# A change to a kernel

A Trainium2 kernel in raw Bass. Each change is traced through the code before it is run; then its result is given, and at the end why.

## The inputs

From the reference program:

~~~python
D_MODEL = 1024
BATCH = 1
SEQ = 256
DEPTH = 2
HEAD_DIM = 64
ATTN_WIDTH = D_MODEL // 2
N_Q_HEADS = ATTN_WIDTH // HEAD_DIM
N_KV_HEADS = 2
GQA_GROUP = N_Q_HEADS // N_KV_HEADS
KV_WIDTH = N_KV_HEADS * HEAD_DIM
WINDOW = 128
BLOCK = 128
N_BUCKETS = 32
MAX_DISTANCE = 128
SSM_GROUP_CH = 16
SSM_WIDTH = D_MODEL // 2
SSM_GROUPS = SSM_WIDTH // SSM_GROUP_CH
SSM_STATE = 64
DT_MIN = 1e-3
DT_MAX = 1e-1
N_BRANCHES = 2
IN_COLS = ATTN_WIDTH + 2 * KV_WIDTH + SSM_WIDTH + N_BRANCHES * D_MODEL
D_FF = 2816
N_EXPERTS = 8
TOP_K = 2
D_FF_EXPERT = 3584
N_DENSE = (DEPTH + 1) // 2
N_MOE = DEPTH // 2
PLE_DIM = 256
DEEPNORM_ALPHA = (2 * DEPTH) ** 0.25
DEEPNORM_BETA = (8 * DEPTH) ** -0.25
LN_EPS = 1e-5
NEG_INF = -1e30
kernel_name = "hybrid_swa_s5_moe_deepnorm"
~~~

The reference program's inputs, by name, type and shape:

~~~text
x: float32 [1, 256, 1024]
p: float32 [2, 1, 256, 256]
rel_bias: float32 [32, 8]
w_in: float32 [2, 1024, 3328]
attn_sinks: float32 [2, 8]
ssm_lambda_re: float32 [2, 32, 64]
ssm_lambda_im: float32 [2, 32, 64]
ssm_log_dt: float32 [2, 32]
ssm_b_re: float32 [2, 32, 64, 16]
ssm_b_im: float32 [2, 32, 64, 16]
ssm_c_re: float32 [2, 32, 16, 64]
ssm_c_im: float32 [2, 32, 16, 64]
ssm_d: float32 [2, 512]
w_glu: float32 [2, 512, 512]
b_glu: float32 [2, 512]
w_branch_attn: float32 [2, 512, 1024]
w_branch_ssm: float32 [2, 512, 1024]
w_out: float32 [2, 1024, 1024]
ln1_g: float32 [2, 1024]
ln1_b: float32 [2, 1024]
ffn_w_gate_up: float32 [1, 1024, 5632]
ffn_w_down: float32 [1, 2816, 1024]
moe_router: float32 [1, 1024, 8]
moe_w_gate_up: float32 [1, 8, 1024, 7168]
moe_w_down: float32 [1, 8, 3584, 1024]
ple_w_proj: float32 [2, 256, 1024]
ple_w_gate: float32 [2, 1024, 1024]
ln2_g: float32 [2, 1024]
ln2_b: float32 [2, 1024]
~~~

## The kernel

This version passes the check below. Parts that the changes do not touch are left out, as marked.

~~~python
from contextlib import ExitStack
import numpy as np
import concourse.bass as bass
from concourse import mybir
F32 = mybir.dt.float32
F32R = mybir.dt.float32r
I32 = mybir.dt.int32
U32 = mybir.dt.uint32
ALU = mybir.AluOpType
ACT = mybir.ActivationFunctionType
AX = mybir.AxisListType.X
P = 128
D = 1024
SEQ = 256
DEPTH = 2
KD = D // P
NB = SEQ // P
HEADS, HD, BUCKETS = 8, 64, 32
AW = 512
KA = AW // P
SG, SCH, SST = 32, 16, 64
CL = 4
NC = SEQ // CL
ST = SG * SST // P
DFF, DFE, NE, PLE = 2816, 3584, 8, 256
# ... lines 26 to 31 left out
FSTEPS = DFF // 256
ESTEPS = DFE // 512
PLAIN_UNITS = 22
DENSE_UNITS = 27
FFN_UNITS = 3 * FSTEPS
# ... lines 37 to 63 left out
def program(nc, x, xT_in, pT_in, relb, hot_in, const_in, sinks, lre_in, lim_in, ldt_in, bc_in,
# ... lines 65 to 67 left out
    with ctx:
        BASE, END = 16512, 229344
        top = [0]
        def place(name, shape, dt=F32, at=None):
# ... lines 72 to 77 left out
        def sem(name):
            return ctx.enter_context(nc.semaphore(name))
# ... lines 80 to 84 left out
        small = place("small", [P, 48, 32])
        pT = place("pT", [P, 2, SEQ])
        xT_at = top[0]
        xT = place("xT", [P, KD, SEQ])
# ... lines 89 to 99 left out
        def overlay(name, shape, dt=F32):
# ... lines 101 to 130 left out
        ident, iota = cst[:, 0:P], cst[:, P:2 * P]
# ... lines 132 to 144 left out
        gth = cut(16 * SEQ, 16, reset=0)
        qT = cut(4 * SEQ, 4)
        kT = cut(2 * SEQ, 2)
# ... lines 148 to 153 left out
        vw = cut(4 * 512, 4)
        cpow = cut(2 * ST * CL * 32, 2).rearrange("p r (a t c) -> p r a t c", a=ST, t=CL)
# ... lines 156 to 158 left out
        gin = cut(ST * 2 * P, ST, 2)
        shifted = cut(ST * SEQ, ST)
        turns = cut(2 * ST * NC, 2, ST)
        assert at[0] == RAW_AT
        raw = cut(4 * ST * SCH, 4, ST)
        assert at[0] <= ARENA // 8 * 8
        bpow = cut(2 * ST * P, 2, reset=prod_at).rearrange("p r (a k c) -> p r a k c", a=ST, k=CL)
        c0 = cut(2 * ST * 32, 2, ST, reset=pr_at)
        aT = cut(4 * SEQ, 4, reset=gin_at)
# ... lines 168 to 173 stand in the diff
        mtmp = vw[:, 2, :].rearrange("p (a b) -> p a b", a=2)
        rows = cut(HEADS * BIAS_W, HEADS, reset=0)
        relb_sb = cut(HEADS * P, HEADS)
        assert at[0] <= 16 * SEQ and BIAS_W <= ST * 32
# ... lines 178 to 181 left out
        PWR, PWI = 16, 24
# ... lines 183 to 197 left out
        bank = [psum[:, i, :] for i in range(8)]
        def halves(b):
            return bank[b][:, :].rearrange("p (a b) -> p a b", a=2)
        OUT_BANKS = (2, 3, 5, 6)
# ... lines 202 to 210 left out
        powers_ready, bias_banks = sem("powers_ready"), (7, 6, 5, 4)
        bias_ps, bias_row, bias_out = sem("bias_row_ready"), sem("bias_row_copied"), sem("bias_row_stored")
# ... lines 213 to 219 stand in the diff
        g_full = sem("gemm_group_full")
        g_free = [sem("gemm_bank0_free"), sem("gemm_bank1_free")]
        u_ready, bu_full, bu_free = sem("u_ready"), sem("bu_full"), sem("bu_free")
# ... lines 223 to 225 left out
        qk_ready = sem("qkv_ready")
# ... lines 227 to 242 left out
        def arrived(eng, u):
            eng.wait_ge(landed[u % RING], 16 * (u // RING + 1))
# ... lines 245 to 256 left out
        def split_used(eng, u, laps=0):
            eng.wait_ge(halves_used, split_index(u) + 1 + laps)
        def plain_used(eng, u):
            l, i = divmod(u, DENSE_UNITS + FFN_UNITS)
            if i < 18:
                eng.wait_ge(g_full, l * GEMM_GROUPS + PLAIN_GROUPS[i])
            elif i < PLAIN_UNITS - 1:
                eng.wait_ge(out_used, 3 * l + i - 17)
            else:
                eng.wait_ge(o_full, 3 * l + 2)
        def make_hi(eng, u, laps=0):
            n = split_index(u)
            eng.wait_ge(landed[u % RING], 16 * (u // RING + 1) + laps * 16)
            if n >= SPLIT:
                eng.wait_ge(halves_used, n - SPLIT + 1 + laps * RING)
            eng.activation(wh[:, u % SPLIT, :], ring[:, u % RING, :], ACT.Copy).then_inc(hi_ready, 1)
        def make_lo(eng, u, laps=0):
            eng.wait_ge(hi_ready, split_index(u) + 1 + laps * RING)
            eng.tensor_tensor(wl[:, u % SPLIT, :], ring[:, u % RING, :], wh[:, u % SPLIT, :].bitcast(F32),
                              ALU.subtract).then_inc(lo_ready, 1)
        class Chain:
            def __init__(self, eng, s):
                self.eng, self.sem, self.n, self.base = eng, s, 0, 0
            def link(self, ins):
# ... lines 281 to 286 stand in the diff
            for q in quarters:
                for k in range(CL):
                    ins = copy(dst[32 * k:32 * k + 32, 2 * g:2 * g + 2, q, :, k:CL], src[32 * q:32 * q + 32, 2 * g:2 * g + 2, :, 0:CL - k])
            ins.then_inc(done, 1)
        def dense_units(l):
# ... lines 292 to 295 left out
            wi = w_in[l]
# ... lines 297 to 306 left out
        def _(sp):
            for row, src in ((LDT, ldt_in), (LIM, lim_in), (LRE, lre_in)):
                sp.dma_start(small[:, row, :], src).then_inc(angle_dma, 16)
            sp.dma_start(xT[:], xT_in.rearrange("(k p) n -> p k n", p=P)).then_inc(xT_dma, 16)
# ... lines 311 to 322 left out
            def small_loads():
                sp.dma_start(raw.rearrange("p a b c -> p (a b c)"), bc_in[0]).then_inc(raw_dma, 16)
                sp.dma_start(cst[:], const_in[:, :]).then_inc(const_dma, 16)
                for dst, src in ((sm_d, d_in), (sm_hb, bglu_in), (sink, sinks)):
                    sp.dma_start(dst, src).then_inc(prep_in, 16)
# ... lines 328 to 334 left out
            for l in range(DEPTH):
                if l:
                    split_used(sp, PLAIN_UNITS)
                    sp.dma_start(raw.rearrange("p a b c -> p (a b c)"), bc_in[l]).then_inc(raw_dma, 16)
# ... lines 339 to 402 left out
        def _(pe):
# ... lines 404 to 431 left out
            for l in range(DEPTH):
                U, G = l * (DENSE_UNITS + FFN_UNITS), l * GEMM_GROUPS
# ... lines 434 to 436 left out
                def project(kind):
                    u, g = state["u"], state["g"]
# ... lines 439 to 449 stand in the diff
                        b = open_group(g + 1)
                        for t in range(NB):
                            for k in range(KD):
                                mm = pe.matmul(b[:, t * P:(t + 1) * P], xT[:, k, t * P:(t + 1) * P], w[:, k, P:2 * P],
                                               start=(k == 0), stop=(k == KD - 1))
                        mm.then_inc(g_full, 1)
                        state["g"] += 1
                    state["u"] += 1
                def turn_maps():
# ... lines 459 to 462 left out
                    for n in range(8):
                        if n >= 4:
                            pe.wait_ge(gin_ready, 8 * l + n - 3)
                        b = bank[4 + n % 4]
                        for t in range(2):
                            for ri in range(2):
# ... lines 469 to 481 stand in the diff
                    pe.wait_ge(gin_ready, 8 * (l + 1))
                    for s in shifted_ready:
                        pe.wait_ge(s, n + 1)
                    if b:
                        pe.wait_ge(bu_free, n)
                    for i in range(8):
                        u4 = shifted[:, 8 * b + i].rearrange("p (m t) -> p m t", t=CL)
                        for ri in range(2):
                            mm = pe.matmul(bank[2 + ri][:, i * NC:(i + 1) * NC], gin[:, 8 * b + i, ri, :], u4[:, :, CL - 1],
                                           start=True, stop=True)
# ... lines 492 to 498 stand in the diff
                    x = xs[b].rearrange("p r (i m) -> p r i m", m=NC)
                    for cc in range(2):
                        for q in range(4):
                            i = 4 * cc + q
                            pe.matmul(y[32 * q:32 * q + 32, cc * SEQ:(cc + 1) * SEQ], local[:, 8 * b + i], shifted[:, 8 * b + i],
                                      start=True, stop=False, skip_group_check=True)
                        for t in range(CL):
                            for ri in range(2):
                                for q in range(4):
                                    i = 4 * cc + q
                                    mm = pe.matmul(y5[32 * q:32 * q + 32, cc, 1:NC, t], cpow[:, ri, 8 * b + i, t], x[:, ri, i, 0:NC - 1],
                                                   start=False, stop=(t == CL - 1 and ri == 1), skip_group_check=True)
                    mm.then_inc(y_full, 1)
                def scores(i):
                    n, kv = i // 2, i % 2
                    if i == 0:
                        pe.wait_ge(qk_ready, 4 * (l + 1))
                    if 4 * l + i >= 1:
                        pe.wait_ge(pt_ready, 4 * l + i)
                    keys = SEQ if n else P
                    for j in range(4):
                        h = 4 * kv + j
                        q = HD * (h % 2)
                        mm = pe.matmul(halves(5 + j % 2)[:, j // 2, SEQ - keys:SEQ], qT[q:q + HD, h // 2, n * P:(n + 1) * P],
                                       kT[q:q + HD, kv, 0:keys], start=True, stop=True)
                    mm.then_inc(sc_full, 1)
                def transpose_probs(i):
                    n = i // 2
                    if i == 0:
                        pe.wait_ge(const_dma, 16)
                    pe.wait_ge(probs, 4 * l + i + 1)
                    for j in range(4):
                        for s in range(1 - n, 2):
                            mm = pe.transpose(bank[5 + j // 2][:, (2 * (j % 2) + s) * P:(2 * (j % 2) + s + 1) * P],
                                              lg[:, j, s * P:(s + 1) * P], ident)
                    mm.then_inc(pt_full, 1)
                def attend(i):
                    n, kv = i // 2, i % 2
                    pe.wait_ge(pt_ready, 4 * l + i + 1)
                    if 4 * l + i >= 1:
                        pe.wait_ge(a_ready, 4 * l + i)
                    for j in range(4):
                        blocks = range(1 - n, 2)
                        for s in blocks:
                            mm = pe.matmul(bank[7][HD * (j % 2):HD * (j % 2) + HD, (j // 2) * P:(j // 2 + 1) * P],
                                           vt[:, s - 1 + n, kv * HD:(kv + 1) * HD], pr[:, 2 * j + s, :],
                                           start=(s == blocks[0]), stop=(s == 1))
                    mm.then_inc(av_full, 1)
                project("u")
                if l == 0:
                    bias_rows(0)
                project("u")
# ... lines 551 to 569 stand in the diff
                transpose_probs(2)
                project("g")
                attend(2), scores(3)
# ... lines 573 to 628 left out
                pe.wait_ge(m_ready, KD * (l + 1))
# ... lines 630 to 649 left out
                if l == 1:
                    pe.wait_ge(rt_lo, 1)
                    pe.wait_ge(pp_read, 3)
                    dst = bank[0][0:NE, 0:SEQ]
# ... lines 654 to 731 left out
            def project(j, o, u, it):
                for kk in (0, 4):
                    pe.wait_ge(lo_ready, split_index(u) + 1 + it * EXPERT_UNITS)
                    for k in range(4):
                        mm = product(bank[HIDDEN_BANKS[j % 2][o]], xgh[:, kk + k, :], xgl[:, kk + k, :], u, 4, k, 0, 512,
                                     kk + k == 0, kk + k == KD - 1)
                    mm.then_inc(halves_used, 1)
                    u += 1
# ... lines 740 to 803 left out
        def _(act):
# ... lines 805 to 807 left out
            def copy_rows(turn):
                for n, b in enumerate(bias_banks):
                    h = 4 * turn + n
                    act.wait_ge(bias_ps, h + 1)
                    act.activation(rows[:, h, :], bank[b][:, 0:BIAS_W], ACT.Copy).then_inc(bias_row, 1)
            for l in range(DEPTH):
                G = l * GEMM_GROUPS
                gate = [0]
                def group(g):
                    act.wait_ge(g_full, G + g + 1)
                    return halves(g % 2)
                def gates():
                    g = 6 + gate[0] if gate[0] < 7 else 15
                    act.activation(gth[:, 2 * gate[0]:2 * gate[0] + 2, :], group(g), ACT.Tanh, scale=0.5).then_inc(g_free[g % 2], 1)
                    gate[0] += 1
                def exp_probs(i):
                    act.wait_ge(soft_in, 2 * (4 * l + i + 1))
                    act.activation(esk, esk, ACT.Exp).then_inc(soft_exp, 1)
                    for j in range(4):
                        part = lg[:, j, (1 - i // 2) * P:]
                        ins = act.activation(part, part, ACT.Exp, bias=neg_mx[:, j:j + 1], accum_out=den[:, j:j + 1])
                    ins.then_inc(soft_exp, 1)
                def copy_probs(i):
                    act.wait_ge(pt_full, 4 * l + i + 1)
                    if 4 * l + i >= 1:
                        act.wait_ge(av_full, 4 * l + i)
                    n = i // 2
                    for j in range(2):
                        src = bank[5 + j][:, :].rearrange("p (h s n) -> p h s n", h=2, s=2)
                        dst = pr[:, 4 * j:4 * j + 4, :].rearrange("p (h s) n -> p h s n", h=2)
                        ins = act.activation(dst[:, :, 1 - n:, :], src[:, :, 1 - n:, :], ACT.Copy)
                    ins.then_inc(pt_ready, 1)
                def copy_attended(i):
                    n, kv = i // 2, i % 2
                    act.wait_ge(av_full, 4 * l + i + 1)
                    src = bank[7][:, 0:2 * P].rearrange("p (c n) -> p c n", c=2)
                    act.activation(aT[:, 2 * kv:2 * kv + 2, n * P:(n + 1) * P], src, ACT.Copy).then_inc(a_ready, 1)
                for g in (0, 1):
                    act.activation(uT[:, 2 * g:2 * g + 2, :], group(g), ACT.Copy).then_inc(u_ready, 1)
                    act.wait_ge(u_ready, 2 * l + g + 1)
# ... lines 848 to 882 stand in the diff
                    g = 13 + m // 2
                    act.wait_ge(g_full, G + g + 1)
                    ins = act.activation(uT[:, m, :], bank[g % 2][:, (m % 2) * SEQ:(m % 2 + 1) * SEQ], ACT.Tanh,
                                         bias=sm_hb[:, 4 * l + m:4 * l + m + 1], scale=0.5)
                    ins.then_inc(glu_th, 1)
                    if m % 2:
                        act.wait_ge(glu_th, 4 * l + m + 1)
                        act.nop().then_inc(g_free[g % 2], 1)
                copy_probs(3), gates(), copy_attended(3)
                U = l * (DENSE_UNITS + FFN_UNITS) + PLAIN_UNITS
                act.wait_ge(m_ready, KD * (l + 1))
                act.wait_ge(pt_dma, 16 * (l + 1))
                act.activation(pTh[:], pT[:], ACT.Copy).then_inc(pT_hi, 1)
                make_hi(act, U), make_hi(act, U + 1)
                def turned(b):
                    for q in range(2):
                        act.wait_ge(t_full, 4 * l + 2 * b + q + 1)
                        src = bank[OUT_BANKS[2 * b + q]][:, :].rearrange("p (k n) -> p k n", k=4)
                        act.activation(xTh[:, 4 * q:4 * q + 4, b * P:(b + 1) * P], src, ACT.Copy).then_inc(xT_hi, 1)
                def copy_projection(b):
                    split_used(act, U)
                    act.wait_ge(ln_ready, 2 * NB * l + b + 1)
                    for o in range(2):
                        ins = act.activation(xa[:, b, o * 512:(o + 1) * 512], bank[(0, 1, 4, 7)[2 * b + o]][:, :], ACT.Copy, scale=0.5)
                    ins.then_inc(pp_read, 1)
                make_hi(act, U + 2)
                turned(0)
                if l == 1:
                    act.wait_ge(rt_dma, 16)
                    act.activation(rth[:], rt, ACT.Copy).then_inc(rt_hi, 1)
# ... lines 913 to 922 left out
                for b in (1, 0):
                    for o in (2 * b, 2 * b + 1):
                        ins = act.activation(pth[:, o, :], bank[OUT_BANKS[o]][:, :], ACT.Tanh, scale=0.5)
                    ins.then_inc(pg_th, 1)
                if l == 0:
# ... lines 928 to 932 left out
                    def hidden_hi(i, par):
# ... lines 934 to 936 left out
                        act.activation(hidh[:, par, :], hff[:], ACT.Copy).then_inc(hid_hi, 1)
                    V = U + 7
# ... lines 939 to 943 left out
                    with act.Fori(1, FSTEPS // 2) as m:
                        laps = m - 1
                        for t in range(2):
                            make_hi(act, V + 3 * t, laps)
                            hidden_tanh(2 * m + 1 + t, t)
                            make_hi(act, V + 3 * t + 1, laps)
                            hidden_hi(2 * m + 1 + t, t)
                            make_hi(act, V + 3 * t + 2, laps)
# ... lines 952 to 957 stand in the diff
                        b, q = i // 2, i % 2
                        src = bank[g % 2][:, :].rearrange("p (k n) -> p k n", k=4)
                        act.activation(xT[:, 4 * q:4 * q + 4, b * P:(b + 1) * P], src, ACT.Copy).then_inc(xT_ready, 1)
                        act.wait_ge(xT_ready, i + 1)
                        act.nop().then_inc(g_free[g % 2], 1)
# ... lines 963 to 965 left out
            def copy_gathered(x0, n0, it):
                for half in range(2):
# ... lines 968 to 972 left out
                    act.activation(xgh[:, 4 * half:4 * half + 4, :], b[:, :].rearrange("p (a b) -> p a b", a=4),
                                   ACT.Copy).then_inc(xg_ready, 1)
# ... lines 975 to 981 left out
            def hidden_hi(i, x, it):
                act.activation(hidh[:, i % 2, :], slot_group(x, it)[:, :], ACT.Copy).then_inc(hT_ready, 1)
            def expert(it, last):
# ... lines 985 to 988 left out
                act.activation(spread[:], slot_group(1, it)[:, 0:2 * P].rearrange("p (a b) -> p a b", a=2),
                               ACT.Copy).then_inc(spread_ready, 1)
                act.wait_ge(spread_ready, it + 1)
                act.nop().then_inc(x_free[1], 1)
# ... lines 993 to 1012 left out
                act.activation(ye[:, 512:1024], bank[3][:, :], ACT.Copy).then_inc(ye_ready, 1)
# ... lines 1014 to 1027 left out
        def _(pool):
# ... lines 1029 to 1032 left out
                    pool.wait_ge(ln_used, 2 * n)
                pool.dma_start(lnp[:], ln_in[n]).then_inc(ln_dma, 16)
# ... lines 1035 to 1088 stand in the diff
                    pool.dma_start(rt, router.rearrange("(k p) n -> p k n", p=P)).then_inc(rt_dma, 16)
                    root(2)
# ... lines 1091 to 1094 left out
        def _(dve):
# ... lines 1096 to 1132 left out
            dve.nop().then_inc(powers_ready, 1)
# ... lines 1134 to 1148 left out
            scratch_a, scratch_b = xb[:, 1, :], lg.rearrange("p a b -> p (a b)")
            def powers(l, n):
                wide = [P, ST, n, SCH]
                return (small[:, r:r + n, l * ST:(l + 1) * ST].rearrange("p k a -> p a k").unsqueeze(3).to_broadcast(wide)
# ... lines 1153 to 1159 stand in the diff
                t1, t2 = (t[:, 0:ST * n * SCH].rearrange("p (a k c) -> p a k c", a=ST, k=n) for t in (scratch_a, scratch_b))
                for rows_, cols_ in halves_of:
                    for ri in range(2):
                        dve.tensor_copy(bpow[rows_, ri, :, 0, cols_], raw[rows_, ri])
                dve.tensor_tensor(t1, br, lr, ALU.mult)
                link(dve.tensor_tensor(t2, bi, li, ALU.mult))
                for rows_, cols_ in halves_of:
                    link(dve.tensor_tensor(bpow[rows_, 0, :, 1:, cols_], t1[rows_], t2[rows_], ALU.subtract))
                dve.tensor_tensor(t1, br, li, ALU.mult)
                link(dve.tensor_tensor(t2, bi, lr, ALU.mult))
                for rows_, cols_ in halves_of:
# ... lines 1171 to 1177 stand in the diff
                dve.tensor_tensor(t[0], raw[:, 2], kr, ALU.mult)
                dve.tensor_tensor(t[1], raw[:, 3], ki, ALU.mult)
                dve.tensor_tensor(t[2], raw[:, 2], ki, ALU.mult)
# ... lines 1181 to 1190 stand in the diff
                dve.tensor_tensor(t1, cr, lr, ALU.mult)
                link(dve.tensor_tensor(t2, ci, li, ALU.mult))
                for rows_, cols_ in halves_of:
                    link(dve.tensor_tensor(cpow[rows_, 0, :, :, cols_], t1[rows_], t2[rows_], ALU.subtract))
                dve.tensor_tensor(t1, cr, li, ALU.mult)
                link(dve.tensor_tensor(t2, ci, lr, ALU.mult))
                for rows_, cols_ in halves_of:
# ... lines 1198 to 1204 stand in the diff
            link(dve.tensor_tensor(sm(NI), sm(RR), sm(SN), ALU.mult))
            link(dve.tensor_tensor(sm(DEN), sm(LRE), sm(LRE), ALU.mult))
# ... lines 1207 to 1218 left out
            dve.tensor_scalar(sm_hb, sm_hb, 0.5, None, ALU.mult).then_inc(params_ready, 1)
            def layer_norm(n, src, dst, b):
# ... lines 1221 to 1229 left out
                dve.tensor_tensor(dst[:, b, :], dst[:, b, :], lnp[:, 1, :], ALU.add).then_inc(ln_ready, 1)
                dve.wait_ge(ln_ready, NB * n + b + 1)
                dve.nop().then_inc(ln_used, 1)
            def add_input(l, blocks):
# ... lines 1234 to 1240 left out
                if 0 in blocks:
                    dve.nop().then_inc(res_ready, 1)
            def first_picks():
                for b in range(NB):
                    dve.tensor_scalar(pick[:, b, :], iota, posm[:, b, 0:1], None, ALU.is_equal)
                    ins = dve.tensor_scalar(pickw[:, b, :], iota, posm[:, b, 0:1], comb[:, b, 0:1], ALU.is_equal, ALU.mult)
                ins.then_inc(pick_ready, 1)
            def route():
# ... lines 1249 to 1256 left out
                dve.tensor_tensor(gts[:, 0:2], top[:, :, 1], top[:, :, 0], ALU.subtract).then_inc(soft_in, 1)
# ... lines 1258 to 1269 left out
                dve.nop().then_inc(sel_ready, 1)
            def assign_slots():
# ... lines 1272 to 1279 left out
                dve.nop().then_inc(routed, 1)
                dve.tensor_copy(npass[0:1, 0:1], cnt[0:1, 0:1]).then_inc(pass_ready, 1)
                dve.wait_ge(pass_ready, 1)
            for l in range(DEPTH):
# ... lines 1284 to 1295 stand in the diff
                    dve.tensor_tensor(prod[:, 0, :], re, co, ALU.mult)
                    dve.tensor_tensor(prod[:, 1, :], im, si, ALU.mult)
                    dve.tensor_tensor(prod[:, 2, :], im, co, ALU.mult)
                    dve.tensor_tensor(prod[:, 3, :], re, si, ALU.mult).then_inc(bu_free, 1)
# ... lines 1300 to 1302 left out
                    for i in range(8):
                        a = l * ST + 8 * b + i
                        for ri in range(2):
                            ins = dve.tensor_tensor_scan(vw[:, 2 + ri, i * NC:(i + 1) * NC], small[:, RHO, a:a + 1].to_broadcast([P, NC]),
                                                         vw[:, ri, i * NC:(i + 1) * NC], 0.0, ALU.mult, ALU.add)
                    link(ins)
                    dve.tensor_tensor(prod[:, 0, :], vw[:, 2, :], co, ALU.mult)
                    dve.tensor_tensor(prod[:, 1, :], vw[:, 3, :], si, ALU.mult)
                    dve.tensor_tensor(prod[:, 2, :], vw[:, 2, :], si, ALU.mult)
                    link(dve.tensor_tensor(prod[:, 3, :], vw[:, 3, :], co, ALU.mult))
# ... lines 1313 to 1318 stand in the diff
                    dve.wait_ge(sc_full, 4 * l + i + 1)
                    if l == 0 and i == 0:
                        dve.wait_ge(bias_dma, 16)
                    if 4 * l + i >= 1:
                        dve.wait_ge(pt_full, 4 * l + i)
                    for j in range(2):
                        h = 4 * kv + j
                        ins = dve.tensor_tensor(lg[:, j:4:2, o:], halves(5 + j)[:, :, o:], bias[:, h:h + 3:2, o:], ALU.add)
                    link(ins)
                    link(dve.tensor_reduce(mx, lg[:, :, o:], AX, ALU.max))
                    sk = sink[:, 8 * l + 4 * kv:8 * l + 4 * kv + 4]
                    link(dve.tensor_tensor(mx, mx, sk, ALU.max))
                    dve.tensor_tensor(esk, sk, mx, ALU.subtract).then_inc(soft_in, 1)
                    dve.tensor_scalar(neg_mx, mx, -1.0, None, ALU.mult).then_inc(soft_in, 1)
                def normalise(i):
                    o = (1 - i // 2) * P
                    dve.wait_ge(soft_exp, 2 * (4 * l + i + 1))
                    link(dve.tensor_tensor(den, den, esk, ALU.add))
                    link(dve.reciprocal(den, den))
                    dve.tensor_tensor(lg[:, :, o:], lg[:, :, o:], den.unsqueeze(2).to_broadcast([P, 4, SEQ - o]),
                                      ALU.mult).then_inc(probs, 1)
                def skip_terms(b):
                    dve.wait_ge(y_full, 2 * l + b + 1)
                    for cc in range(2):
                        ch = 2 * b + cc
# ... lines 1344 to 1359 stand in the diff
                for k in range(KD):
                    g = 16 + k
                    dve.wait_ge(g_full, G + g + 1)
                    a = bank[g % 2]
                    link(dve.scalar_tensor_tensor(out=mtmp[:, 0, :], in0=gth[:, k, :], scalar=1.0, in1=a[:, 0:SEQ],
# ... lines 1365 to 1367 left out
                    dve.nop().then_inc(g_free[g % 2], 1)
                    dve.tensor_tensor(mT[:, k, :], mtmp[:, 0, :], mtmp[:, 1, :], ALU.add).then_inc(m_ready, 1)
                    dve.wait_ge(m_ready, KD * l + k + 1)
                if l == 0:
                    dve.wait_ge(x_dma, 16)
                link(dve.tensor_scalar(xa[:], xa[:], ALPHA, None, ALU.mult))
# ... lines 1374 to 1379 stand in the diff
                    for o in range(2):
                        part = xa[:, b, o * 512:(o + 1) * 512]
# ... lines 1382 to 1384 left out
                    if b == 0:
                        make_lo(dve, U + 2)
                        if l == 1:
                            dve.wait_ge(rt_hi, 1)
                            dve.tensor_tensor(rtl[:], rt, rth[:].bitcast(F32), ALU.subtract).then_inc(rt_lo, 1)
                for i in range(4):
# ... lines 1391 to 1393 left out
                    dve.tensor_tensor(xTl[part], bank[OUT_BANKS[i]][:, :].rearrange("p (k n) -> p k n", k=4), xTh[part].bitcast(F32),
                                      ALU.subtract).then_inc(xT_lo, 1)
# ... lines 1396 to 1399 left out
                else:
# ... lines 1401 to 1406 left out
                    for s in x_free:
                        dve.nop().then_inc(s, 1)
                    dve.wait_ge(pg_th, 4)
                    dve.nop().then_inc(outer_added, 1)
# ... lines 1411 to 1416 left out
                def hidden_lo(i, par):
                    dve.wait_ge(hid_hi, i)
                    dve.tensor_tensor(hidl[:, par, :], hff[:], hidh[:, par, :].bitcast(F32), ALU.subtract).then_inc(h_ready, 1)
                    dve.wait_ge(h_ready, i)
                if l == 0:
                    V = U + 7
# ... lines 1423 to 1449 left out
            def picks(n):
                for b in range(NB):
                    slot = posm[:, b, bass.ds(n, 1)]
                    dve.tensor_scalar(pick[:, b, :], iota, slot, None, ALU.is_equal)
                    ins = dve.tensor_scalar(pickw[:, b, :], iota, slot, comb[:, b, bass.ds(n, 1)], ALU.is_equal, ALU.mult)
                ins.then_inc(pick_ready, 1)
            def gathered_lo(x0, n, it):
                for half in range(2):
                    dve.wait_ge(xg_ready, n + half + 1)
                    x = x0 + half
                    dve.tensor_tensor(xgl[:, 4 * half:4 * half + 4, :], bank[5 + x % 2][:, :].rearrange("p (a b) -> p a b", a=4),
                                      xgh[:, 4 * half:4 * half + 4, :].bitcast(F32), ALU.subtract).then_inc(xg_lo, 1)
                    dve.wait_ge(xg_lo, n + half + 1)
                    dve.nop().then_inc(x_free[x % 2], 1)
# ... lines 1464 to 1469 left out
            def hidden_lo(i, x, it):
                dve.wait_ge(hT_ready, it * ESTEPS + i + 1)
                dve.tensor_tensor(hidl[:, i % 2, :], bank[5 + x % 2][:, :], hidh[:, i % 2, :].bitcast(F32),
                                  ALU.subtract).then_inc(hT_lo, 1)
# ... lines 1474 to 1570 left out
~~~

## The check

Each version is built for the chip and then run in the instruction-level simulator with its race detector on. The run must end, and the outputs must be finite and agree with the reference within bounds. A version can fail by a data race, a semaphore race, a deadlock, NaN or inf, wrong values, a read of memory that it has not written, or a refusal by the build. The simulator fills memory that was never written with NaN and refuses most reads of bytes that still belong to an earlier tile.

## Change 1, to the kernel above

~~~diff
--- before.py
+++ after.py
@@ -168,6 +168,7 @@
         yT = cut(4 * SEQ, 4)
         mT = cut(KD * SEQ, KD)
         assert at[0] == gin_at + ST * 2 * P
+        ltmp = gth[:, 14:16, :].rearrange("p a b -> p (a b)")
         uT = xb[:, 0, :].rearrange("p (c n) -> p c n", c=4)
         xs = (xb[:, 1, :].rearrange("p (r n) -> p r n", r=2), vw[:, 0:2, :])
         ga, sT = (prod[:, 2 * i:2 * i + 2, :].rearrange("p a (t n) -> p (a t) n", t=2) for i in range(2))
@@ -213,7 +214,8 @@
         pt_dma, ln_dma, rt_dma, out_dma = sem("ple_input_landed"), sem("ln_landed"), sem("router_landed"), sem("out_stored")
         dve_step, pool_step, final_step = sem("vector_step"), sem("pool_step"), sem("vector_final_step")
         exp_in, exp_out = sem("prep_for_scalar"), sem("prep_from_scalar")
-        params_ready, turns_ready, raw_dma, zeroed = sem("params_ready"), sem("turns_ready"), sem("state_maps_landed"), sem("zeroed")
+        turns_used = sem("turns_used")
+        params_ready, turns_ready, raw_dma, zeroed = sem("params_ready"), sem("turns_ready"), sem("state_maps_landed"), [sem("zeroed_by_pool"), sem("zeroed_by_scalar")]
         bpow_ready, cpow_ready = sem("input_powers_ready"), sem("output_powers_ready")
         gin_full, gin_ready = sem("input_maps_turned"), sem("input_maps_ready")
         local_full, local_ready, shifted_ready = sem("local_maps_full"), sem("local_maps_ready"), [sem("shifted_by_scalar"), sem("shifted_by_pool")]
@@ -281,6 +283,25 @@
                 ins.then_inc(self.sem, 1)
                 self.n += 1
                 self.eng.wait_ge(self.sem, self.base + self.n)
+        def make_turns(eng, link, temps, l):
+            co, si = turns[:, 0], turns[:, 1]
+            eng.memset(co[:, :, 0:1], 1.0)
+            link(eng.memset(si[:, :, 0:1], 0.0))
+            for j in range(6):
+                k = 1 << j
+                n = min(ST, 256 // k)
+                for a in range(0, ST, n):
+                    s0 = l * ST + a
+                    wr = small[:, PWR + 2 + j, s0:s0 + n].unsqueeze(2).to_broadcast([P, n, k])
+                    wi = small[:, PWI + 2 + j, s0:s0 + n].unsqueeze(2).to_broadcast([P, n, k])
+                    t1, t2 = (t[:, 0:n * k].rearrange("p (a b) -> p a b", a=n) for t in temps)
+                    c_in, c_out, s_in, s_out = co[:, a:a + n, 0:k], co[:, a:a + n, k:2 * k], si[:, a:a + n, 0:k], si[:, a:a + n, k:2 * k]
+                    eng.tensor_tensor(c_out, c_in, wr, ALU.mult)
+                    eng.tensor_tensor(t1, s_in, wi, ALU.mult)
+                    eng.tensor_tensor(s_out, s_in, wr, ALU.mult)
+                    link(eng.tensor_tensor(t2, c_in, wi, ALU.mult))
+                    eng.tensor_tensor(c_out, c_out, t1, ALU.subtract)
+                    link(eng.tensor_tensor(s_out, s_out, t2, ALU.add))
         def shift_inputs(copy, g, quarters, done):
             src = uT.rearrange("p c (m t) -> p c m t", t=CL)
             dst = shifted.rearrange("p (c q) (m t) -> p c q m t", q=4, t=CL)
@@ -439,11 +460,10 @@
                     w = slot(u, KD)
                     arrived(pe, u)
                     b = open_group(g)
-                    for t in range(2):
-                        for q, m in ((0, HD), (HD, HD)) if kind == "kv" else ((0, P),):
-                            for k in range(KD):
-                                mm = pe.matmul(b[q:q + m, t * SEQ:(t + 1) * SEQ], w[:, k, t * m:(t + 1) * m], xT[:, k, :],
-                                               start=(k == 0), stop=(k == KD - 1))
+                    for t in range(1 if kind == "kv" else 2):
+                        for k in range(KD):
+                            mm = pe.matmul(b[:, t * SEQ:(t + 1) * SEQ], w[:, k, t * P:(t + 1) * P], xT[:, k, :],
+                                           start=(k == 0), stop=(k == KD - 1))
                     mm.then_inc(g_full, 1)
                     state["g"] += 1
                     if kind == "kv":
@@ -469,13 +489,20 @@
                                 mm = pe.transpose(b[:, (2 * t + ri) * P:(2 * t + ri + 1) * P],
                                                   bpow[:, ri, 2 * n + t].rearrange("p k c -> p (k c)"), ident)
                         mm.then_inc(gin_full, 1)
-                def local_maps():
-                    pe.wait_ge(cpow_ready, l + 1)
+                def local_products():
+                    pe.wait_ge(cpow_ready, 2 * l + 1)
                     pe.wait_ge(gin_ready, 8 * (l + 1))
-                    for i in range(ST):
+                    for c in range(4):
                         for ri in range(2):
-                            mm = pe.matmul(bank[7][:, i * 32:(i + 1) * 32], bpow[:, ri, i].rearrange("p k c -> p (k c)"), c0[:, ri, i],
-                                           start=(ri == 0), stop=(ri == 1))
+                            for q in range(4):
+                                mm = pe.matmul(bank[7][32 * q:32 * q + 32, c * P:(c + 1) * P], c0[:, ri, 4 * c + q],
+                                               bpow[:, ri, 4 * c + q].rearrange("p k c -> p (k c)"),
+                                               start=(ri == 0), stop=(ri == 1), skip_group_check=True)
+                    mm.then_inc(local_full, 1)
+                def turn_local():
+                    pe.wait_ge(local_ready, 2 * l + 1)
+                    for c in range(4):
+                        mm = pe.transpose(bank[7][:, c * P:(c + 1) * P], ltmp[:, c * P:(c + 1) * P], ident)
                     mm.then_inc(local_full, 1)
                 def input_states(b):
                     n = 2 * l + b
@@ -492,7 +519,8 @@
                     mm.then_inc(bu_full, 1)
                 def output_states(b):
                     n = 2 * l + b
-                    pe.wait_ge(local_ready, l + 1)
+                    pe.wait_ge(local_ready, 2 * (l + 1))
+                    pe.wait_ge(cpow_ready, 2 * (l + 1))
                     pe.wait_ge(xs_ready, n + 1)
                     y = bank[4 if b == 0 else 2]
                     y5 = y[:, :].rearrange("p (c m t) -> p c m t", c=2, t=CL)
@@ -551,19 +579,18 @@
                 if l == 0:
                     bias_rows(1)
                 project("q")
+                project("q")
                 turn_maps()
-                project("q")
-                input_states(0)
                 project("kv")
-                local_maps(), input_states(1), scores(0)
+                local_products(), input_states(0), scores(0)
                 project("g")
-                output_states(0)
+                turn_local(), input_states(1)
                 project("g")
-                transpose_probs(0), output_states(1)
+                transpose_probs(0)
                 project("g")
-                attend(0), scores(1)
+                attend(0), scores(1), output_states(0)
                 project("g")
-                transpose_probs(1)
+                transpose_probs(1), output_states(1)
                 project("g")
                 attend(1), scores(2)
                 project("g")
@@ -848,35 +875,38 @@
                     act.nop().then_inc(g_free[g], 1)
                     if l == 0:
                         copy_rows(g)
-                        act.wait_ge(zeroed, 3)
+                        act.wait_ge(zeroed[0], 3)
                     shift_inputs(lambda d, s: act.activation(d, s, ACT.Copy), g, (0, 1, 2), shifted_ready[0])
                 for g in (2, 3):
                     src = group(g)
                     act.activation(qT[:, 2 * (g - 2):2 * (g - 1), :], src, ACT.Copy, scale=HD ** -0.5).then_inc(qk_ready, 1)
                     act.wait_ge(qk_ready, 4 * l + g - 1)
                     act.nop().then_inc(g_free[g % 2], 1)
-                    if g == 2:
-                        for n in range(8):
-                            act.wait_ge(gin_full, 8 * l + n + 1)
-                            dst = gin[:, 2 * n:2 * n + 2].rearrange("p a r n -> p (a r n)")
-                            act.activation(dst, bank[4 + n % 4][:, :], ACT.Copy).then_inc(gin_ready, 1)
-                act.activation(kT, group(4), ACT.Copy).then_inc(qk_ready, 1)
+                for n in range(8):
+                    act.wait_ge(gin_full, 8 * l + n + 1)
+                    dst = gin[:, 2 * n:2 * n + 2].rearrange("p a r n -> p (a r n)")
+                    act.activation(dst, bank[4 + n % 4][:, :], ACT.Copy).then_inc(gin_ready, 1)
+                for kv in range(2):
+                    for q in (0, HD):
+                        ins = act.activation(kT[q:q + HD, kv, :], group(4)[kv * HD:(kv + 1) * HD, 0, :], ACT.Copy)
+                ins.then_inc(qk_ready, 1)
                 act.wait_ge(qk_ready, 4 * l + 3)
                 act.nop().then_inc(g_free[0], 1)
                 act.wait_ge(g_full, G + 6)
                 act.activation(vt, bank[1][:, 0:2 * P].rearrange("p (a b) -> p a b", a=2), ACT.Copy).then_inc(qk_ready, 1)
                 act.wait_ge(qk_ready, 4 * l + 4)
                 act.nop().then_inc(g_free[1], 1)
-                act.wait_ge(local_full, l + 1)
+                act.wait_ge(local_full, 2 * l + 1)
+                act.activation(ltmp, bank[7][:, :], ACT.Copy).then_inc(local_ready, 1)
+                act.wait_ge(local_full, 2 * l + 2)
                 act.activation(local.rearrange("p a c -> p (a c)"), bank[7][:, :], ACT.Copy).then_inc(local_ready, 1)
                 if l == 0:
                     act.wait_ge(bias_out, 16)
-                gates()
-                exp_probs(0), gates(), copy_probs(0), gates()
+                gates(), exp_probs(0), gates(), copy_probs(0), gates(), copy_attended(0)
+                exp_probs(1), gates(), copy_probs(1), gates()
                 act.wait_ge(gelu_in, l + 1)
                 act.activation(ga, ga, ACT.Tanh, scale=GELU_C).then_inc(gelu_th, 1)
-                copy_attended(0)
-                exp_probs(1), gates(), copy_probs(1), gates(), copy_attended(1)
+                copy_attended(1)
                 exp_probs(2), gates(), copy_probs(2), gates(), copy_attended(2)
                 exp_probs(3)
                 for m in range(4):
@@ -952,6 +982,11 @@
                     V += 6 * (FSTEPS // 2 - 1)
                     hidden_tanh(FSTEPS, 0), hidden_hi(FSTEPS, 0), make_hi(act, V)
                     assert V + 1 == DENSE_UNITS + FFN_UNITS
+                    split_used(act, V)
+                    for v in (bpow.rearrange("p r a k c -> p (r a k c)"), c0.rearrange("p r a c -> p (r a c)"),
+                              cpow.rearrange("p r a t c -> p (r a t c)")):
+                        ins = act.activation(v, iota[:, 0:1].to_broadcast([P, v.shape[1]]), ACT.Copy)
+                    ins.then_inc(zeroed[1], 1)
                     for i in range(4):
                         g = 24 + i
                         act.wait_ge(g_full, g + 1)
@@ -1035,54 +1070,32 @@
             def zero(*views):
                 for v in views:
                     ins = pool.memset(v, 0.0)
-                ins.then_inc(zeroed, 1)
+                ins.then_inc(zeroed[0], 1)
             def zero_maps():
                 zero(bpow.rearrange("p r a k c -> p (r a k c)"))
                 zero(cpow.rearrange("p r a t c -> p (r a t c)"), c0.rearrange("p r a c -> p (r a c)"))
-            def make_turns(l):
-                link = c.link
-                co, si = turns[:, 0], turns[:, 1]
-                pool.memset(co[:, :, 0:1], 1.0)
-                link(pool.memset(si[:, :, 0:1], 0.0))
-                for j in range(6):
-                    k = 1 << j
-                    n = min(ST, 256 // k)
-                    for a in range(0, ST, n):
-                        s0 = l * ST + a
-                        wr = small[:, PWR + 2 + j, s0:s0 + n].unsqueeze(2).to_broadcast([P, n, k])
-                        wi = small[:, PWI + 2 + j, s0:s0 + n].unsqueeze(2).to_broadcast([P, n, k])
-                        t1, t2 = (pT[:, i, 0:n * k].rearrange("p (a b) -> p a b", a=n) for i in range(2))
-                        c0_, c1_, s0_, s1_ = co[:, a:a + n, 0:k], co[:, a:a + n, k:2 * k], si[:, a:a + n, 0:k], si[:, a:a + n, k:2 * k]
-                        pool.tensor_tensor(c1_, c0_, wr, ALU.mult)
-                        pool.tensor_tensor(t1, s0_, wi, ALU.mult)
-                        pool.tensor_tensor(s1_, s0_, wr, ALU.mult)
-                        link(pool.tensor_tensor(t2, c0_, wi, ALU.mult))
-                        pool.tensor_tensor(c1_, c1_, t1, ALU.subtract)
-                        link(pool.tensor_tensor(s1_, s1_, t2, ALU.add))
-                pool.nop().then_inc(turns_ready, 1)
             def root(n):
                 for b in range(NB):
                     pool.wait_ge(var_ready, NB * n + b + 1)
                     pool.tensor_tensor(rstd, veps, half_neg, ALU.pow).then_inc(rstd_ready, 1)
             zero_maps()
             zero(shifted.rearrange("p a n -> p (a n)"))
-            pool.wait_ge(powers_ready, 1)
-            make_turns(0)
             pool.dma_start(pT[:], pT_in[0].rearrange("(k p) n -> p k n", p=P)).then_inc(pt_dma, 16)
             load_ln(0)
             for l in range(DEPTH):
                 for g in range(2):
                     pool.wait_ge(u_ready, 2 * l + g + 1)
                     shift_inputs(pool.tensor_copy, g, (3,), shifted_ready[1])
+                if l == 0:
+                    pool.wait_ge(turns_used, 1)
+                    make_turns(pool, c.link, (vw[:, 3, 0:256], vw[:, 3, 256:512]), 1)
+                    pool.nop().then_inc(turns_ready, 1)
                 pool.wait_ge(pT_lo, l + 1)
                 if l == 0:
                     root(0)
                     load_ln(1)
-                    make_turns(1)
                     split_used(pool, PLAIN_UNITS)
                     pool.dma_start(pT[:], pT_in[1].rearrange("(k p) n -> p k n", p=P)).then_inc(pt_dma, 16)
-                    split_used(pool, DENSE_UNITS + FFN_UNITS - 1)
-                    zero_maps()
                     root(1)
                     load_ln(2)
                 else:
@@ -1153,7 +1166,7 @@
                         for r in (LAR, LAI))
             def input_powers(l):
                 dve.wait_ge(raw_dma, 16 * (l + 1))
-                dve.wait_ge(zeroed, 3 * l + 1)
+                dve.wait_ge(zeroed[l], 1)
                 n = CL - 1
                 lr, li = powers(l, n)
                 br, bi = (raw[:, i].unsqueeze(2).to_broadcast([P, ST, n, SCH]) for i in range(2))
@@ -1171,7 +1184,7 @@
                     ins = dve.tensor_tensor(bpow[rows_, 1, :, 1:, cols_], t1[rows_], t2[rows_], ALU.add)
                 ins.then_inc(bpow_ready, 1)
                 dve.wait_ge(bpow_ready, l + 1)
-            def output_powers(l):
+            def output_maps(l):
                 wide = [P, ST, SCH]
                 kr, ki = (small[:, r, l * ST:(l + 1) * ST].unsqueeze(2).to_broadcast(wide) for r in (CRE, CIM))
                 t = [v[:, n:n + ST * SCH].rearrange("p (a c) -> p a c", a=ST) for v in (scratch_a, scratch_b) for n in (0, 256)]
@@ -1181,10 +1194,12 @@
                 link(dve.tensor_tensor(t[3], raw[:, 3], kr, ALU.mult))
                 dve.tensor_tensor(raw[:, 0], t[0], t[1], ALU.subtract)
                 link(dve.tensor_tensor(raw[:, 1], t[2], t[3], ALU.add))
-                dve.wait_ge(zeroed, 3 * l + 2)
+                dve.wait_ge(zeroed[l], 2 - l)
                 for rows_, cols_ in halves_of:
                     dve.tensor_copy(c0[rows_, 0, :, cols_], raw[rows_, 0])
-                    dve.tensor_scalar(c0[rows_, 1, :, cols_], raw[rows_, 1], -1.0, None, ALU.mult)
+                    ins = dve.tensor_scalar(c0[rows_, 1, :, cols_], raw[rows_, 1], -1.0, None, ALU.mult)
+                ins.then_inc(cpow_ready, 1)
+            def output_powers(l):
                 lr, li = powers(l, CL)
                 cr, ci = (raw[:, i].unsqueeze(2).to_broadcast([P, ST, CL, SCH]) for i in range(2))
                 t1, t2 = (v.rearrange("p (a k c) -> p a k c", a=ST, k=CL) for v in (scratch_a, scratch_b))
@@ -1198,7 +1213,7 @@
                     ins = dve.scalar_tensor_tensor(out=cpow[rows_, 1, :, :, cols_], in0=t1[rows_], scalar=-1.0, in1=t2[rows_],
                                                    op0=ALU.mult, op1=ALU.subtract)
                 ins.then_inc(cpow_ready, 1)
-                dve.wait_ge(cpow_ready, l + 1)
+                dve.wait_ge(cpow_ready, 2 * (l + 1))
             input_powers(0)
             link(dve.tensor_tensor(sm(NR), sm(RR), sm(CS), ALU.mult))
             link(dve.tensor_scalar(sm(NR), sm(NR), -1.0, None, ALU.add))
@@ -1284,12 +1299,15 @@
                 G = l * GEMM_GROUPS
                 if l:
                     input_powers(l)
-                output_powers(l)
+                output_maps(l)
+                if l == 0:
+                    make_turns(dve, link, (scratch_a[:, 0:256], scratch_b[:, 0:256]), 0)
                 def scan_states(b):
                     n = 2 * l + b
                     if b == 0:
-                        dve.wait_ge(turns_ready, l + 1)
-                        dve.wait_ge(local_full, l + 1)
+                        if l:
+                            dve.wait_ge(turns_ready, l)
+                        dve.wait_ge(local_full, 2 * l + 1)
                     co, si = (turns[:, i, 8 * b:8 * b + 8, :].rearrange("p a m -> p (a m)") for i in range(2))
                     re, im = bank[2][:, :], bank[3][:, :]
                     dve.wait_ge(bu_full, n + 1)
@@ -1313,6 +1331,8 @@
                     dve.tensor_tensor(xs[b][:, 0, :], prod[:, 0, :], prod[:, 1, :], ALU.subtract)
                     dve.tensor_tensor(xs[b][:, 1, :], prod[:, 2, :], prod[:, 3, :], ALU.add).then_inc(xs_ready, 1)
                     dve.wait_ge(xs_ready, n + 1)
+                    if n == 1:
+                        dve.nop().then_inc(turns_used, 1)
                 def logits(i):
                     n, kv = i // 2, i % 2
                     o = (1 - n) * P
@@ -1344,16 +1364,18 @@
                         ins = dve.scalar_tensor_tensor(out=yT[:, ch, :], in0=uT[:, ch, :], scalar=sm_d[:, 4 * l + ch:4 * l + ch + 1],
                                                        in1=bank[4 if b == 0 else 2][:, cc * SEQ:(cc + 1) * SEQ], op0=ALU.mult, op1=ALU.add)
                     link(ins)
-                scan_states(0), scan_states(1), logits(0), skip_terms(0), normalise(0), skip_terms(1)
+                output_powers(l)
+                scan_states(0), logits(0), scan_states(1), normalise(0), logits(1), skip_terms(0), normalise(1), skip_terms(1)
                 link(dve.tensor_tensor(ga, yT, yT, ALU.mult))
                 link(dve.tensor_scalar(ga, ga, 0.044715, 1.0, ALU.mult, ALU.add))
                 dve.tensor_tensor(ga, ga, yT, ALU.mult).then_inc(gelu_in, 1)
+                logits(2)
                 dve.wait_ge(gelu_th, l + 1)
                 link(dve.scalar_tensor_tensor(out=ga, in0=ga, scalar=1.0, in1=yT, op0=ALU.add, op1=ALU.mult))
                 dve.tensor_scalar(ga, ga, 0.5, None, ALU.mult).then_inc(gelu_ready, 1)
+                normalise(2)
                 dve.wait_ge(gelu_ready, l + 1)
                 link(dve.tensor_scalar(yT, ga, 0.5, None, ALU.mult))
-                logits(1), normalise(1), logits(2), normalise(2)
                 logits(3), normalise(3)
                 dve.wait_ge(glu_th, 4 * (l + 1))
                 dve.scalar_tensor_tensor(out=sT, in0=uT, scalar=1.0, in1=yT, op0=ALU.add, op1=ALU.mult).then_inc(s_ready, 1)
@@ -1374,6 +1396,8 @@
                 U = l * (DENSE_UNITS + FFN_UNITS) + PLAIN_UNITS
                 dve.wait_ge(pT_hi, l + 1)
                 dve.tensor_tensor(pTl[:], pT[:], pTh[:].bitcast(F32), ALU.subtract).then_inc(pT_lo, 1)
+                if l == 0:
+                    dve.wait_ge(turns_ready, 1)
                 make_lo(dve, U), make_lo(dve, U + 1)
                 for b in range(NB):
                     dve.wait_ge(o_full, (NB + 1) * l + b + 1)
~~~

### Trace

1. Hunks in order.
- `ltmp` becomes a view of `gth[:, 14:16]`.
- Semaphores: `turns_used` is new, and `zeroed` becomes a list of two.
- `make_turns` becomes shared, taking engine, link and temporaries.
- `project("kv")` makes K once, in `b[:, 0:SEQ]`.
- `local_maps` splits into `local_products` and `turn_local`, both on bank 7.
- `output_states` has new wait counts, and the PE order moves.
- ACT: gin copies follow both q copies, `kT` takes four copies, `ltmp` is copied, gates and exps are reordered, and layer 1's maps are zeroed from `iota[:, 0:1]`.
- Pool: turns 0 are gone, turns 1 use `vw[:, 3]`, and late zeroing is gone.
- DVE: `output_maps`/`output_powers` are split, turns 0 are made here, scans and softmax are reordered, and a `turns_ready` wait is added.

2. Does `ltmp` hit live bytes? `gth` spans words 0 to 4095, so `ltmp` is 3584 to 4095. In layer 0 `rows` and `relb_sb` lie over it. The assertion gives 8*BIAS_W + 1024 <= 4096, so `rows` ends by 3072 and the outgoing DMA of `rows` is clear. `relb_sb` can overlap. Its readers are PE `bias_rows`, issued before `local_products`, and ACT writes `ltmp` only after `local_full >= 2l+1`. The final gate writes 14:16 from group 15, after `copy_probs(3)`, long after `turn_local`. Layer 0's gate readers on DVE precede `m_ready`, which ACT waits for.

3. Is the local map the same matrix? The old form had `bpow` stationary and `c0` moving, giving [128, 32] at columns 32i. The new form gives [32, 128] at rows 32q, columns 128c, with i = 4c+q. Transposing block c puts q's rows at columns 128c+32q = 32i, so they match. Flags: for c=0 the four starts hit four different quadrants, then four accumulates follow. At c=1 each start clears bits only, after c=0's sums are closed. For c=3 the same holds.

4. Counts. For l=0 `local_full` goes 1, 2 and `local_ready` 1, 2; for l=1 they go 3, 4. `turn_local` waits 1 then 3, and ACT waits 1, 2 then 3, 4. `output_states` waits 2 then 4. `cpow_ready` takes one from `output_maps` and one from `output_powers`: products wait 1, 3, and outputs 2, 4. Bank 7 is rewritten only after the `ltmp` copy increments. `attend(0)` takes bank 7 after `pt_ready`, which ACT raises after the local copy.

5. K copies. Rows 0:64 of bank 0 hold kv head 0 and rows 64:128 head 1. ACT writes `kT[q:q+HD, kv, :]` from `group(4)[kv*HD:..., 0, :]`, which is the old duplicated layout. Starts are 0 and 64, fp32 PSUM reads. Only the last copy increments, and ScalarE's queue is strict FIFO. The V part still reads `w[:, k, P:2 * P]`.

6. Can the new order deadlock (l=0)?
- PE runs q, q, turns, kv, products, `input_states(0)`, `scores(0)`, group 6, `turn_local`. ACT has copied groups 4 and 5 and then `ltmp`, so `turn_local` goes.
- `input_states(1)` needs `bu_free` 1 from scan 0, which needs `local_full` 1, already given.
- DVE `logits(0)` needs `sc_full` 1, then scan 1 needs `bu_full` 2, then `normalise(0)` needs `soft_exp` 2.
- PE group 7, `transpose_probs(0)`, group 8 (bank freed by gate 6), `attend(0)`, `scores(1)`, outputs 0. DVE `logits(1)` needs `sc_full` 2, and `skip_terms(0)` needs `y_full` 1.
- Group 9 needs gate 7. `transpose_probs(1)` needs `probs` 2, given after `skip_terms(0)`. Outputs 1 gives `y_full` 2, and DVE sends `gelu_in`.
- ACT finishes gate 10 before waiting for gelu; PE group 10 follows outputs 1 and needs nothing from gelu. `logits(2)` needs `sc_full` 3, after `attend(1)`, which needs `a_ready` 1, given by the moved `copy_attended(0)`.
- Groups 11 and 12 need gates 9 and 10. No cycle. Layer 1 adds four or two to most of the same counts and eight to `soft_exp`.

7. Aliases under the new order. `aT` and `yT` lie on `gin`. `copy_attended(0)` waits for `av_full`, issued after `input_states(1)`, and `skip_terms(0)` waits for `y_full`, later still. `prod` lies on `bpow`, covered by the `local_full` wait. `pr` lies on `c0`, read by products before `pt_full`. `xs[0]` is `xb[:, 1]`: no DVE step between scan 0 and outputs 0 writes it, since `output_powers` ran before the scans. `lg` as `scratch_b` is also finished by then.

8. Turns. DVE makes layer 0's with a link before every dependent read; for j=5, n=8, k=32, two trips of 256 words fit the temporaries. `powers_ready` loses its Pool waiter, but Pool now waits on `turns_used`, raised by DVE much later. That nop follows `dve.wait_ge(xs_ready, n + 1)`, so scan 1's reads of `turns` and `vw[:, 3]` are complete. `mtmp` is `vw[:, 2]`, disjoint. Layer 1 waits for `turns_ready` 1, the only value.

9. Do the feed-forward overlays touch `vw[:, 3]` while Pool writes it? DVE waits for `turns_ready` before its first `make_lo`, which guards what follows from `lo_ready`. ACT's `pTh` and first `make_hi` writes, and DVE's `pTl`, are not behind that wait. The overlay addresses are left out, so this stays open.

10. Zeroing. `zeroed[0]` reaches 1, 2, 3; DVE waits 1 and `2 - l` = 2, and ACT waits 3. For l=1 both waits ask for `zeroed[1] >= 1`, raised once after all three writes. `split_used(act, V)` has V = DENSE_UNITS + FFN_UNITS - 1, the unit Pool waited for before. Widths are 4096, 1024, 4096. ACT's read of `cst` is ordered after its landing through `transpose_probs`' `const_dma` wait and `pt_full`. The value must be zero: `iota` column 0 is compared with slot numbers, which suggests 0, but its contents are left out.

11. The `pT` load now starts with no wait. The removed temporaries were Pool's own use of `pT`. Whether the omitted DVE preparation uses `pT` or `lnp` is not visible.

12. Weighing. Counts, matrix layout, order and printed aliases all hold. The riskiest new access is Pool's write to `vw[:, 3]`: against earlier reads it is closed by the `xs_ready` wait before `turns_used`, and against later overlays by `dve.wait_ge(turns_ready, 1)` as far as the printed lines show. A race at an unseen overlay is the main residue, with `iota`'s first column behind it. The forecast is a pass.

Verdict before the run: it passes the check (chance of passing: 77 in 100).

### Result

The version failed with a data race.

~~~text
RaceCondition: Single-core race (core 0)
WRITE(arena_63) without proper synchronization with prior op WRITE(arena_63) which is Pool instruction #9, but this WRITE is only synchronized with Pool instructions through #5.
Prior Instruction I-6087 :  PL Memset out=[dt.float32@arena_63_set+20736:[[27912, 128], [1, 4096]]] mode=Const constant=0  update:S[zeroed_by_pool]++1
Current Instruction I-6091 :  PL TensorCopy wait:S[u_ready]>=1 out=[dt.float32@arena_63_set+21504:[[27912, 32], [1024, 2], [1, 256]]] in=[dt.float32@xb_51_set+196608:[[2048, 32], [1, 512]]] 
~~~

## Trying a fix

The prior write is Pool's memset of `shifted`, 4096 words at 20736, raising `zeroed_by_pool`. The current write is Pool's first `shift_inputs` copy for quarter 3: 21504 is 20736 + 3*256. It waits only for `u_ready` 1, which ACT raises before its own `zeroed[0]` wait for 3, so Pool instruction #9 is not covered. Removing `make_turns(0)` from Pool set this off: its `c.link` waits on later Pool steps stood between memset and copy and ordered them. A repair must make Pool wait for its third zeroing. Before the layer loop one wait covers all four copies of both groups, and the two loads still issue first. ACT and DVE already wait on `zeroed`; Pool's layer 1 turns keep their links, so no other printed place has the slip.

~~~diff
--- before.py
+++ after.py
@@ -1083,4 +1083,5 @@
             pool.dma_start(pT[:], pT_in[0].rearrange("(k p) n -> p k n", p=P)).then_inc(pt_dma, 16)
             load_ln(0)
+            pool.wait_ge(zeroed[0], 3)
             for l in range(DEPTH):
                 for g in range(2):
~~~

Two calls of `zero` in `zero_maps` and one for `shifted` raise `zeroed[0]` to exactly 3, all issued before the new wait, so it can be met and covers the memset before any Pool copy. It adds no space or cycle. What remains is what the first race may have hidden: an unseen overlay on `vw[:, 3]`, the `pT` load that lost its `powers_ready` wait, or a nonzero first column of `iota`. A pass is more likely than not. Chance of passing: 72 in 100.

The patched version passed the check.

The run confirms that one completion wait for the third zeroing, placed before the layer loop, closes the race, and the check found no further fault behind it; the patched version was not run on a chip. The patch cures the fault and takes back no part of the change. The same wait inside the loop, under `if l == 0` ahead of the first `shift_inputs`, would also do. The run did not test the change's hunks one by one.

## Why change 1 failed

Order on Pool's own queue is no completion wait: the Trainium skill's GPSIMD page says consecutive Pool instructions are no barrier between Q7 cores. Before the change, the links supplied one by accident. The copies for k = 1 to 3 start at partitions 32, 64 and 96, so other cores cleared their bytes, and a late zero could erase inputs; at k = 0 the cores coincide. The reported copy is the one with k = 0, where the check asks for the wait all the same; the exposure between cores lies in the three copies after it. A chip is therefore exposed, though the long path to `u_ready` may hide it.

The trace in hindsight. The slip began with an omission in step 8. It noted that "`powers_ready` loses its Pool waiter", but did not list the waits inside the removed `make_turns(0)`. Step 11 looked at the same removal and asked only about `pT` and `lnp`.

Step 10 checked `zeroed[0]` for DVE and ACT ("ACT waits 3") and never asked who makes Pool wait, although Pool also writes `shifted`. Pool's queue order was silently taken as enough. Step 12's sentence that order and printed aliases "all hold" is therefore false as well: the unordered pair of writes to `shifted` is in the printed lines. The same step named Pool's write to `vw[:, 3]` the riskiest access and forecast a pass, and both were wrong. For g = 1 the gap is closed, since `u_ready` 2 comes after ACT's wait and carries the clearing with it; g = 0 has no such help.

The residues named in steps 9 and 12, the overlay on `vw[:, 3]` and the value of `iota[:, 0:1]`, also stand in the patched version, and its check raised nothing there.

To carry over. When a block of linked Pool instructions is removed or moved, list, against a data race like this one, the Pool accesses before it and after it that share bytes, at least one of each pair a write, and find a completion wait or an explicit drain that still orders each pair; Pool's queue order does not order its cores.
